# A change to a kernel

A Trainium2 kernel in raw Bass. Each change is traced through the code before it is run; then its result is given, and at the end why.

## The inputs

From the reference program:

~~~python
D_MODEL = 1024
BATCH = 1
SEQ = 512
DEPTH = 2
HEAD_DIM = 64
N_HEADS_A = 8
N_HEADS_B = 8
N_KV_HEADS_B = 2
DILATED_BRANCHES = ((128, 1), (512, 4), (2048, 16))
WINDOW_B = 128
REL_BUCKETS = 32
REL_MAX_DIST = 1024
N_REL_HEADS = N_HEADS_A + N_HEADS_B
D_ATTN_IN = (3 * N_HEADS_A + N_HEADS_B + 2 * N_KV_HEADS_B) * HEAD_DIM
D_ATTN_OUT = (N_HEADS_A + N_HEADS_B) * HEAD_DIM
RWKV_HEAD = 64
RWKV_HEADS = D_MODEL // RWKV_HEAD
DECAY_LORA = 64
AAA_LORA = 64
GATE_LORA = 128
D_FF = 4 * D_MODEL
N_ATTN_LAYERS = (DEPTH + 1) // 2
N_RWKV_LAYERS = DEPTH // 2
NORM_EPS = 1e-6
GN_EPS = 64e-5
NEG_INF = -1e30
F32 = jnp.float32
DEPTH_2 = 1
PLE_DIM = 256
S5_WIDTH = 512
S5_GROUP = 16
S5_GROUPS = S5_WIDTH // S5_GROUP
S5_STATE = 64
S5_DT_MIN = 1e-3
S5_DT_MAX = 1e-1
LRU_WIDTH = 1280
LRU_HEADS = 10
LRU_HEAD_DIM = LRU_WIDTH // LRU_HEADS
LRU_C = 8.0
CONV_WIDTH = 4
IN_COLS = 2 * S5_WIDTH + 2 * LRU_WIDTH + 2 * D_MODEL
_drawn_inputs = setup_inputs
def setup_inputs(seed=0):
    out = dict(first_inputs(seed))
    for name, value in second_inputs(seed + 1).items():
        if name != "x":
            out[name + "_2"] = value
    return out
def setup_inputs(seed=0):
    import zlib
    import numpy as np
    out = dict(_drawn_inputs(seed))
    spreads = {}
    factors = {'attn_sink': 8.0,
     'rk_gn_b': 4.613,
     'rk_w1': 5.709,
     'rk_w2': 6.013,
     's5_a_re_2': 64.0,
     's5_a_im_2': 37.576,
     's5_log_dt_2': 45.056,
     's5_b_re_2': 52.864,
     's5_b_im_2': 54.632,
     's5_c_re_2': 52.768,
     's5_c_im_2': 51.952,
     'conv_b_2': 5.697,
     'lru_b_a_2': 44.761,
     'lru_b_x_2': 8.0,
     'g_post_2': 2.849}
    for name, (base, spread) in spreads.items():
        noise = np.random.default_rng([zlib.crc32(name.encode()), seed]).standard_normal(out[name].shape)
        drawn = base * np.exp(spread * noise) if base else spread * noise
        out[name] = __import__('jax').numpy.asarray(drawn.astype(out[name].dtype))
    for name, factor in factors.items():
        out[name] = (out[name] * factor).astype(out[name].dtype)
    return out
~~~

## The kernel

This version passes the check below. Parts that the changes do not touch are left out, as marked.

~~~python
from contextlib import ExitStack
import numpy as np
import concourse.bass as bass
from concourse import mybir
P = 128
SEQ = 512
D = 1024
DT = D // P
FF = 4 * D
FT = FF // P
HEAD = 64
NORM_EPS = 1e-6
GN_EPS = 64e-5
NEG = -1e30
ARENA = 30800
UPB = 8
RING = 4
AHEAD = 2
BLOCK = UPB * P
CH = 64
NCH = SEQ // CH
LEVELS = 6
S5W, S5G, S5N = 512, 32, 64
ST = S5G * S5N // P
XT = S5W // P
LRUW = 1280
LT = LRUW // P
CONV = 4
# ... lines 29 to 35 left out
SINK_W = 3 * P + SEQ
# ... lines 37 to 66 left out
FIRST_BLOCK, FIRST_TILE, LAST_TILE, SPLIT_COUNT = plan()
# ... lines 68 to 151 left out
def program(nc, t, out):
    ctx = ExitStack()
    with ctx:
        def sb(name, width):
            return ctx.enter_context(nc.sbuf_tensor(name, [P, width], F32))
        sems = {}
        def sem(name):
            if name not in sems:
                sems[name] = ctx.enter_context(nc.semaphore(name))
            return sems[name]
        def rounded(name, buf, width, first=0, dtype=F32R):
# ... lines 163 to 171 left out
        sq = sb("sq", 2 * SEQ)
# ... lines 173 to 176 left out
        arena = sb("arena", ARENA)
        ps = ctx.enter_context(nc.psum_tensor("ps", [P, 8 * SEQ], F32))
        lines_dram = nc.dram_tensor("bias_lines", [16, 2 * SEQ], F32)
        tables_dram = nc.dram_tensor("s5_tables", [ST, P, 2 * SEQ], F32)
        top = [0]
        def take(width):
            a = arena[:, top[0]:top[0] + width]
            top[0] += width
            assert top[0] <= ARENA, top[0]
            return a
# ... lines 187 to 192 left out
        def bank(b, width=SEQ):
            return ps[:, b * SEQ:b * SEQ + width]
# ... lines 195 to 204 left out
        def const(name, i=0, width=P):
            return consts[:, CONSTS[name] + i * width:CONSTS[name] + (i + 1) * width]
# ... lines 207 to 211 left out
        def of_head(a, e):
            return a[e * HEAD:(e + 1) * HEAD, :]
        def chunks(a):
            return a.rearrange("p (c s) -> p c s", c=NCH)
        def columns_of_level(a, l, h):
# ... lines 217 to 222 stand in the diff
            0, 48, 56, 56 + ST, 56 + 2 * ST, 56 + 3 * ST, 56 + 4 * ST, 56 + 5 * ST, 56 + 6 * ST, 56 + 7 * ST]
        SP4, SP8 = 56 + 8 * ST, 56 + 8 * ST + LT
        def derived(at, n=1):
# ... lines 226 to 232 left out
        bias = [take(SINK_W) for _ in range(4)]
# ... lines 234 to 256 left out
        kk = take(DT * SEQ)
        kTr = take(DT * SEQ)
        r_mix_hi = rounded("r_mix_hi", arena, DT * SEQ, top[0])
        vTr = take(DT * SEQ)
# ... lines 261 to 263 left out
        pair0 = top[0]
# ... lines 265 to 271 left out
        of_u, of_ring, of_ring_hi = [[b[:, n * SEQ:(n + 1) * SEQ] for n in range(RING * BLOCK // SEQ)]
                                     for b in (u, ring, ring_hi_values)]
        over_mixes = [take(SEQ) for _ in range(2 * DT)]
        beside = [take(SEQ) for _ in range((ARENA - top[0]) // SEQ - 1)] + [spare[:, :]]
# ... lines 276 to 290 stand in the diff
                return (lambda per, c=0: i * per + c) if 0 <= i < DT else None
            for i in range(DT):
                body(i % 2, of_pair(i), of_pair(i - 1), of_pair(i + 1))
        def pair_tile(buf, n):
            return buf[:, bass.ds(n(SEQ), SEQ)]
        def pair_col(name, n, d=0):
            return cols[:, bass.ds(n(1, COLS[name] + d * DT), 1)]
# ... lines 298 to 347 left out
        y_ready, y_taken = sem("y_ready"), sem("y_taken")
# ... lines 349 to 351 left out
        def _(sp):
# ... lines 353 to 409 left out
            stream(FIRST_BLOCK["r"] + RING, FIRST_BLOCK["o"])
            with sp.Fori(1, DT) as i:
                sp.wait_ge(sem("z_ready"), i * 6)
# ... lines 413 to 419 stand in the diff
                sp.wait_ge(sem(f"table_stored_{n}"), 16 * ST // 2)
            sp.dma_start(s5b[:, :], t["s5_b"]).then_inc(sem("s5b_landed"), 16)
# ... lines 422 to 436 left out
        def _(pe):
# ... lines 438 to 630 left out
            def hidden_product(n, step, d, b):
                k = 2 * step + d
                rows = slice(d * HEAD, (d + 1) * HEAD) if step < 2 else slice(0, P)
                nc.tensor.matmul(bank(4 * d + b), lora2[rows, k * P:(k + 1) * P],
                                 [lo_w, lo_w, lo_a, lo_a, lo_g[0], lo_g[1]][k][rows, :],
                                 start=True, stop=True).then_inc(sem("z_ready"), 1)
# ... lines 637 to 640 left out
                    pe.wait_ge(sem("z_taken"), 2 * step)
# ... lines 642 to 683 left out
            def each_scored(d, F):
                for c in range(NCH):
                    for e in range(2):
                        rows, crossed, at = slice(e * HEAD, (e + 1) * HEAD), slice((1 - e) * HEAD, (2 - e) * HEAD), slice(c * CH, (c + 1) * CH)
                        chain = nc.tensor.matmul(B[d][crossed, at], F["al"][rows, at], F["be"][rows, at], start=True, stop=True)
                        if c == NCH - 1 and e == 1:
# ... lines 690 to 695 stand in the diff
                    for name, crossed in (("ka", False), ("be", True)):
                        for e in range(2):
                            rows, half = slice(e * HEAD, (e + 1) * HEAD), 1 - e if crossed else e
                            mm = nc.tensor.matmul(outs[e][half * HEAD:(half + 1) * HEAD, at], F[name][rows, at],
# ... lines 700 to 709 left out
            def out_variances(n):
                for d in range(2):
                    pe.wait_ge(sem("o_squared"), n(2, d + 1))
                    nc.tensor.matmul(O[d], const("head_sum"), dev[d], start=True, stop=True
                                     ).then_inc(sem("var_ready"), 1)
            def pair(parity, n, prev, nxt):
                F = feats[parity]
                def bonus_quarter(x, q):
# ... lines 718 to 755 stand in the diff
                            pe.wait_ge(sem("t_turned"), n(8, k - 1))
                        pe.wait_ge(sem("x_taken"), n(10, k + 1))
                        each_half(B[d], R[d]["TT"], R[d]["X"], l, 1 - d).then_inc(sem("dt_ready"), 1)
                        if nxt and l <= 2 and d == 0:
                            if l == 1:
                                pe.wait_ge(sem("lora2_landed"), nxt(16, 16))
                                pe.wait_ge(sem("masked_v"), n(6, 2))
                            else:
# ... lines 764 to 769 stand in the diff
                            else:
# ... lines 771 to 848 stand in the diff
                pe.wait_ge(sem("y_split"), x + 1)
# ... lines 850 to 917 left out
        def _(act):
# ... lines 919 to 922 left out
            def split_high(b, i=0, step=0):
                slot = slice(b % RING * BLOCK, (b % RING + 1) * BLOCK)
                act.wait_ge(landed[b % RING], i * (16 * step // RING) + 16 * (b // RING + 1))
                nc.scalar.activation(ring_hi[:, slot], ring[:, slot], ACT.Copy).then_inc(sem("weights_high"), 1)
# ... lines 927 to 1142 left out
            def kk_square(x):
                if x >= 2:
                    act.wait_ge(sem("kk_summed"), x - 1)
                nc.scalar.activation(sq[:, x % 2 * SEQ:(x % 2 + 1) * SEQ], tile(kTr, x), ACT.Square,
                                     scale=col("k_k", x)).then_inc(sem("kk_squared"), 1)
            def kk_root(x):
                act.wait_ge(sem("kk_clamped"), x + 1)
                nc.scalar.activation(tile(kk, x), tile(kk, x), ACT.Sqrt).then_inc(sem("kk_root"), 1)
            def feature(n, F, step, d, b=3):
# ... lines 1152 to 1158 stand in the diff
                                         ).then_inc(sem("z_taken"), 1)
                else:
                    nc.scalar.activation(F[d]["g"], z, ACT.Copy).then_inc(sem("z_taken"), 1)
            def features(n, F, step, b=3):
                for d in range(2):
                    feature(n, F, step, d, b)
            def decays(n, F, d):
                act.wait_ge(sem("decay_scanned"), n(2, d + 1))
                nc.scalar.activation(F[d]["ka"], F[d]["ro"], ACT.Exp, scale=DECAY).then_inc(sem("decays_ready"), 1)
                act.wait_ge(sem("decays_ready"), n(4, 2 * d + 1))
                nc.scalar.activation(F[d]["ro"], F[d]["ro"], ACT.Exp, scale=-DECAY).then_inc(sem("decays_ready"), 1)
# ... lines 1170 to 1214 left out
            def taken(dst, src, name):
                nc.scalar.activation(dst, src, ACT.Copy).then_inc(sem(name), 1)
# ... lines 1217 to 1225 left out
            def y_high(n):
                act.wait_ge(sem("pair_done"), n(1, 1))
                nc.scalar.activation(pair_tile(y_hi, n), pair_tile(rT, n), ACT.Copy).then_inc(sem("y_high"), 1)
# ... lines 1229 to 1236 stand in the diff
                        half, made = [columns_of_level(a, l, 1 - d) for a in (R[d]["X"], bank(4 * d))]
                        taken(half, made, "x_taken")
# ... lines 1239 to 1285 stand in the diff
            take_out("o", 5, kTr, splits=AHEAD)
            mlp(1, 6)
# ... lines 1288 to 1387 left out
        def _(dve):
# ... lines 1389 to 1650 left out
            def ends(a, d):
                return chunks(a)[:, :, CH - 1] if d == 0 else chunks(a)[:, :, 0]
# ... lines 1653 to 1659 stand in the diff
                dve.wait_ge(sem("z_taken"), n(6, 3 + d))
                TS(F[d]["kd"], F[d]["be"], pair_col("k_a", n), der[:, bass.ds(n(1, OMKA), 1)], ALU.mult, ALU.add
                   ).then_inc(sem("kd_factor"), 1)
            def decayed_kk(n, F, ends_at, d):
                r = F[d]
                to, at, first = [(slice(1, CH), slice(0, CH - 1), 0), (slice(0, CH - 1), slice(1, CH), CH - 1)][d]
                al, by = chunks(r["al"]), chunks(pair_tile(kk, n))
                dve.wait_ge(sem("decays_ready"), n(4, 2 * (d + 1)))
                V_.tensor_copy(ends_at[d], ends(r["ro"], d)).then_inc(sem("p_end_ready"), 1)
# ... lines 1669 to 1671 left out
            def decayed_r(n, F, d):
                dve.wait_ge(sem("p_end_ready"), n(2, d + 1))
                dve.wait_ge(sem("al_ready"), n(2, d + 1))
                TT(F[d]["ro"], F[d]["ro"], pair_tile(rT, n), ALU.mult).then_inc(sem("features_v"), 1)
            def bonus_terms(n, F, d):
                r = F[d]
                dve.wait_ge(sem("features_p"), n(2, d + 1))
# ... lines 1679 to 1697 stand in the diff
                STT(out=o_sb[d], in0=o_sb[d], scalar=pair_col("gn_b", n), in1=F[d]["g"], op0=ALU.add, op1=ALU.mult
                    ).then_inc(sem("dir_gated"), 1)
            def out_summed(n):
                dve.wait_ge(sem("dir_gated"), n(2, 2))
                TT(pair_tile(rT, n), o_sb[0], o_sb[1], ALU.add).then_inc(sem("pair_done"), 1)
            def y_low(n):
                dve.wait_ge(sem("y_high"), n(1, 1))
                TT(pair_tile(y_lo, n), pair_tile(rT, n), pair_tile(y_hi, n).bitcast(F32), ALU.subtract
                   ).then_inc(sem("y_split"), 1)
# ... lines 1707 to 1720 stand in the diff
                        k = 2 * (l - 1) + d
                        dve.wait_ge(sem("dt_ready"), n(10, k + 1))
                        old, new, own = [columns_in_chunks(a, l, 1 - d) for a in
                                         (chunks(R[d]["T"]), chunks(bank(4 * d + 1)), mask("level", (1 - d) * LEVELS + l))]
                        V_.copy_predicated(old, own.bitcast(mybir.dt.int32), new).then_inc(sem("t_updated"), 1)
# ... lines 1726 to 1787 stand in the diff
            for d in range(2):
                kd_factor(first, feats[0], d)
# ... lines 1790 to 1907 left out
        def _(pool):
# ... lines 1909 to 1933 left out
            split_stream(FIRST_BLOCK["up0a"], FIRST_BLOCK["r"])
# ... lines 1935 to 1974 stand in the diff
            split_stream(FIRST_BLOCK["o"], FIRST_BLOCK["w_in"])
            pool.wait_ge(y_ready, FIRST_TILE["w_in"])
            G.memset(lrux.rearrange("p (t n) -> p t n", t=LT)[:, :, 0:CONV - 1], 0.0).then_inc(sem("conv_zeroed"), 1)
# ... lines 1978 to 2019 left out
    both = lambda w: np.concatenate([w[0, 0], w[0, 1]], axis=1)
# ... lines 2021 to 2024 left out
    parts = {"qk": units(qk), "v": units(v), "attn_out": units(wo),
             "lora_w": units(both(a["rk_w1"])), "lora_a": units(both(a["rk_a1"])), "lora_g": units(both(a["rk_g1"])),
             "r": units(a["rk_w_r"][0]), "k": units(a["rk_w_k"][0]), "rv": units(a["rk_w_v"][0]), "o": units(a["rk_w_o"][0]),
             "w_in": np.stack([w_in[IN_COLUMN[name] + x] for name, x in IN_TILES]), "glu": units(glu), "w_bs": units(a["w_bs_2"][0]), "lru": lru,
             "w_bl": units(a["w_bl_2"][0]), "w_out": units(a["w_out_2"][0]), "ple": units(a["w_ple_2"][0]),
             "gate": units(a["w_ple_gate_2"][0])}
    half = FF // 2
    for n in range(2):
        for part, at in (("a", slice(0, half)), ("b", slice(half, FF))):
# ... lines 2034 to 2042 left out
        half = slice(64 * d, 64 * d + 64)
# ... lines 2044 to 2062 left out
        j, n, rows = g // 2, S5N * (g % 2), g * 16 % P
# ... lines 2064 to 2080 left out
~~~

## The check

Each version is built for the chip and then run in the instruction-level simulator with its race detector on. The run must end, and the outputs must be finite and agree with the reference within bounds. A version can fail by a data race, a semaphore race, a deadlock, NaN or inf, wrong values, a read of memory that it has not written, or a refusal by the build. The simulator fills memory that was never written with NaN and refuses most reads of bytes that still belong to an earlier tile. The race detector takes semaphore waits and drains, with what follows from them, as order. Queue order serves between TensorE's matmuls and transposes, except in the row-tile case below; on another engine it does not order a compute instruction's write after an earlier compute instruction's read, whatever the distance. It also counts as data races, when nothing orders them, two engines on one PSUM bank and 32-partition quadrant, reads included; two matmuls from different row tiles of one tiling mode into one bank and quadrant; and two Pool instructions in which different Q7 cores both read or both write the same 16 partitions, the cores being counted from each operand's start partition. A wait on an engine's compute instruction covers its earlier compute instructions. Most reads of SBUF or PSUM bytes last written under another tensor's name are refused, padding included.

## Change 1, to the kernel above

~~~diff
--- before.py
+++ after.py
@@ -217,6 +217,8 @@
             return a.rearrange("p (b h w) -> p b h w", h=2, w=1 << l)[:, :, h, :]
         def columns_in_chunks(a, l, h):
             return a.rearrange("p c (b h w) -> p c b h w", h=2, w=1 << l)[:, :, :, h, :]
+        def parts(d):
+            return ps[:, 4 * d * SEQ:(4 * d + 2) * SEQ].rearrange("p (c x s) -> p c x s", c=NCH, x=2)
         def mask(name, i):
             return const(name, i, CH).unsqueeze(1).to_broadcast([P, NCH, CH])
         MU0, OMKA, DT_, X_, TH_, MAG, PHH, PHL, ZRE, ZIM = [
@@ -276,15 +278,15 @@
         FEATURES = ["al", "ro", "ka", "be", "kd", "g"]
         homes = [of_u + of_ring_hi[4:], of_ring_hi[0:4] + over_mixes[0:8]]
         feats = [[{name: home[6 * d + n] for n, name in enumerate(FEATURES)} for d in range(2)] for home in homes]
-        R = [{name: over_mixes[8 + 4 * d + n] for n, name in enumerate(["Ma", "M0", "M1", "T"])} for d in range(2)]
+        R = [{"T": over_mixes[12 + d], "L": of_ring[4 + d], "X": of_ring[6 + d], "TT": of_ring[d]} for d in range(2)]
+        o_sb, dev = beside[2:4], beside[4:6]
+        joined = [arena[:, pair0 + (8 + 2 * d) * SEQ:pair0 + (10 + 2 * d) * SEQ].rearrange("p (n s) -> p n s", n=2)
+                  for d in range(2)]
         for d in range(2):
-            for n, name in enumerate(["L", "TT"]):
-                R[d][name] = of_ring[2 * d + n]
-            R[d]["X"] = of_ring[4 + d]
-        w_sb, *s_sb_rw = [[beside[0][:, (2 * k + d) * CH:(2 * k + d + 1) * CH] for d in range(2)] for k in range(3)]
-        v_st, v_u = beside[1], [sq[:, e * SEQ:(e + 1) * SEQ] for e in range(2)]
-        o_sb, dev = beside[2:4], beside[4:6]
-        st_p = [take(CH) for _ in range(2)]
+            R[d]["Ma"], R[d]["alT"] = over_mixes[8 + 2 * d], over_mixes[9 + 2 * d]
+            R[d]["M0"], R[d]["M1"] = [over_mixes[14:16], beside[0:2]][d]
+            R[d]["Q"], R[d]["step"], R[d]["S"] = R[d]["Ma"], R[d]["alT"], R[d]["T"]
+        v_u = [[sq[:, e * SEQ:(e + 1) * SEQ] for e in range(2)], of_ring[2:4]]
         p_end = [[take(NCH) for _ in range(2)] for _ in range(2)]
         def over_pairs(body):
             def of_pair(i):
@@ -413,7 +415,9 @@
                 load_lora2(i)
             sp.wait_ge(sem("t_updated"), 10 * DT)
             b0, t0 = FIRST_BLOCK["w_in"], FIRST_TILE["w_in"]
-            stream(FIRST_BLOCK["o"], b0 + RING)
+            stream(FIRST_BLOCK["o"], FIRST_BLOCK["o"] + 2)
+            sp.wait_ge(sem("o_ready_rw"), 2 * DT)
+            stream(FIRST_BLOCK["o"] + 2, b0 + RING)
             sp.wait_ge(y_ready, t0)
             sp.wait_ge(sem("sq_used"), means_before(9))
             for n in range(2):
@@ -690,6 +694,25 @@
                             chain.then_inc(sem("scores_ready"), 1)
                         direct = nc.tensor.matmul(C[d][rows, at], F["ka"][rows, at], F["al"][rows, at], start=True, stop=True)
                 direct.then_inc(sem("scores_ready"), 1)
+            def each_turned_al(d, F, v=None):
+                for c in range(NCH):
+                    for e in range(2):
+                        rows, crossed, at = slice(e * HEAD, (e + 1) * HEAD), slice((1 - e) * HEAD, (2 - e) * HEAD), slice(c * CH, (c + 1) * CH)
+                        if v is not None:
+                            mm = nc.tensor.matmul(O[0][rows, at], v[rows, at], const("center", 0, CH)[rows, :], start=True, stop=True)
+                            if c == NCH - 1 and e == 1:
+                                mm.then_inc(sem("scores_ready"), 1)
+                        mm = nc.tensor.matmul(A[d][crossed, at], F["al"][rows, at], const("eye", 0, CH)[rows, :], start=True, stop=True)
+                mm.then_inc(sem("scores_ready"), 1)
+            def last_inner(d):
+                for c in range(NCH):
+                    for e in range(2):
+                        rows, crossed, at = slice(e * HEAD, (e + 1) * HEAD), slice((1 - e) * HEAD, (2 - e) * HEAD), slice(c * CH, (c + 1) * CH)
+                        mm = nc.tensor.matmul(A[d][rows, at], R[d]["L"][rows, at], R[d]["T"][rows, at], start=True, stop=True)
+                        if c == NCH - 1 and e == 1:
+                            mm.then_inc(sem("x_ready"), 1)
+                        mm = nc.tensor.matmul(C[d][crossed, at], R[d]["Ma"][rows, at], v_u[0][e][rows, at], start=True, stop=True)
+                mm.then_inc(sem("inner_ready"), 1)
             def each_stacked(outs, F, b, whole=True):
                 for c in range(NCH):
                     at = slice(c * CH, (c + 1) * CH)
@@ -718,38 +741,41 @@
                     at = slice(q * P, (q + 1) * P)
                     if q == 0:
                         pe.wait_ge(sem("bonus_terms"), n(2, x + 1))
-                        if nxt:
-                            pe.wait_ge(sem("z_taken"), nxt(6, 5 + x))
+                        pe.wait_ge(sem("inner_added"), n(4, 1 + x))
                     for e in range(2):
                         rows = slice(e * HEAD, (e + 1) * HEAD)
                         mm = nc.tensor.matmul(C[x][rows, at], const("head_sum")[rows, rows], F[x]["kd"][rows, at], start=True, stop=True)
                     if q == 3:
                         mm.then_inc(sem("bonus_ready"), 1)
-                def quarter(j, half):
-                    if 2 <= j < 6:
-                        bonus_quarter(j // 2 - 1, 2 * (j % 2) + half)
                 if prev:
                     pe.wait_ge(sem("bonus_done"), prev(2, 2))
+                else:
+                    pe.wait_ge(sem("z_taken"), n(6, 6))
                 for d in range(2):
                     pe.wait_ge(sem("features_v"), n(2, d + 1))
                     pe.wait_ge(sem("features_p"), n(2, d + 1))
                     each_scored(d, F[d])
                 if prev:
-                    out_variances(prev)
+                    pe.wait_ge(sem("o_copied"), prev(2, 1))
+                each_turned_al(0, F[0], pair_tile(vTr, n))
+                each_turned_al(1, F[1])
                 for l in range(1, LEVELS):
                     for d in range(2):
                         k = 2 * (l - 1) + d
                         if l == 1:
                             pe.wait_ge(sem("l_copied"), n(2, d + 1))
-                        if l == 1:
                             pe.wait_ge(sem("t_started"), n(2, d + 1))
+                            pe.wait_ge(sem("inner_taken"), n(6, 1 + d))
                         else:
                             pe.wait_ge(sem("t_updated"), n(10, k - 1))
-                        each(A[d], R[d]["L"], R[d]["T"]).then_inc(sem("x_ready"), 1)
-                        if l == 5 and d == 0:
-                            pe.wait_ge(sem("v_staged"), n(1, 1))
-                            pe.wait_ge(sem("turned"), n(4, 2))
-                            each_turned(O[0], v_st, "center").then_inc(sem("scores_ready"), 1)
+                        if l < LEVELS - 1:
+                            each(A[d], R[d]["L"], R[d]["T"]).then_inc(sem("x_ready"), 1)
+                        else:
+                            pe.wait_ge(sem("turned"), n(4, 2 * d + 1))
+                            last_inner(d)
+                    if nxt and l == LEVELS - 1:
+                        pe.wait_ge(sem("turned"), n(4, 2))
+                        hidden_product(nxt, 2, 0, 3)
                     for d in range(2):
                         k = 2 * (l - 1) + d
                         if l > 1:
@@ -764,6 +790,9 @@
                                 pe.wait_ge(sem("z_taken"), nxt(6, 2))
                             for other in range(2):
                                 hidden_product(nxt, l - 1, other, 2)
+                        if prev and l == 1 and d == 1:
+                            pe.wait_ge(sem("v_turned"), n(1, 1))
+                            out_variances(prev)
                         if l == 3:
                             if nxt:
                                 pe.wait_ge(sem("z_taken"), nxt(6, 4))
@@ -771,78 +800,99 @@
                                 pe.wait_ge(sem("masked_v"), n(6, 2))
                             if prev:
                                 pe.wait_ge(sem("deviation"), prev(2, d + 1))
+                            else:
+                                pe.wait_ge(sem("v_turned"), n(1, 1))
                             each_stacked([C[d], O[d]], F[d], F[d]["ro"]).then_inc(sem("scores_ready"), 1)
                         if l == 4:
                             pe.wait_ge(sem("masked_v"), n(6, 2 * d + 4))
                             each_stacked([C[d], O[d]], F[d], const("eye", 0, CH), False
                                          ).then_inc(sem("scores_ready"), 1)
-                    if nxt and l == 5:
-                        for d in range(2):
-                            pe.wait_ge(sem("turned"), n(4, 2 * d + 2))
-                            hidden_product(nxt, 2, d, 2)
-                pe.wait_ge(sem("turned"), n(4, 4))
-                pe.wait_ge(sem("v_turned"), n(1, 1))
-                for j in range(NCH):
-                    for d in range(2):
-                        k = 2 * j + d
-                        c = j if d == 0 else NCH - 1 - j
-                        at = slice(c * CH, (c + 1) * CH)
+                if nxt:
+                    pe.wait_ge(sem("turned"), n(4, 4))
+                    hidden_product(nxt, 2, 1, 3)
+                def of_step(j, d):
+                    c = j if d == 0 else NCH - 1 - j
+                    return c, slice(c * CH, (c + 1) * CH)
+                def state_added(j, d, alone):
+                    _, at = of_step(j, d)
+                    for e in range(2):
+                        mm = nc.tensor.matmul(B[d][e * HEAD:(e + 1) * HEAD, at], F[d][("ka", "be")[e]][:, at], v_u[d][e][:, at],
+                                              start=True, stop=alone)
+                    return mm
+                def outputs(j, d):
+                    _, at = of_step(j, d)
+                    for e in range(2):
+                        rows = slice(e * HEAD, (e + 1) * HEAD)
                         if j:
-                            pe.wait_ge(sem("state_ready"), n(14, k - 1))
+                            nc.tensor.matmul(O[d][rows, at], R[d]["S"][rows, at], F[d]["ro"][rows, at], start=True, stop=False)
+                    for e in range(2):
+                        rows = slice(e * HEAD, (e + 1) * HEAD)
+                        mm = nc.tensor.matmul(O[d][rows, at], v_u[d][e][:, at], R[d][("M0", "M1")[e]][:, at],
+                                              start=j == 0, stop=True)
+                    return mm
+                for d in range(2):
+                    pe.wait_ge(sem("t_updated"), n(10, 2 * (LEVELS - 2) + d + 1))
+                    pe.wait_ge(sem("inner_taken"), n(6, 3 + d))
+                    for j in range(NCH):
+                        c, at = of_step(j, d)
+                        for e in range(2):
+                            crossed = slice((1 - e) * HEAD, (2 - e) * HEAD)
+                            mm = nc.tensor.matmul(ps[crossed, 4 * d * SEQ + c * 2 * CH:4 * d * SEQ + (c + 1) * 2 * CH],
+                                                  R[d]["T"][crossed, at], joined[d][crossed, :, at], start=True, stop=True)
+                    mm.then_inc(sem("inner_ready"), 1)
+                for d in range(2):
+                    pe.wait_ge(sem("inner_taken"), n(6, 5 + d))
+                    pe.wait_ge(sem("turned"), n(4, 2 * d + 2))
+                    for j in range(1, NCH - 1):
+                        _, at = of_step(j, d)
                         for e in range(2):
                             rows, crossed = slice(e * HEAD, (e + 1) * HEAD), slice((1 - e) * HEAD, (2 - e) * HEAD)
-                            if j == 0:
-                                mm = nc.tensor.matmul(A[d][crossed, 0:CH], R[d]["Ma"][rows, at], v_u[e][rows, at],
-                                                      start=True, stop=True)
-                            else:
-                                mm = nc.tensor.matmul(A[d][crossed, 0:CH], F[d]["al"][rows, at], s_sb_rw[j % 2][d][rows, :],
-                                                      start=False, stop=True)
-                        mm.then_inc(sem("w_ready"), 1)
-                    quarter(j, 0)
+                            mm = nc.tensor.matmul(C[d][rows, at], R[d]["Q"][crossed, at], F[d][("ka", "be")[e]][crossed, at],
+                                                  start=True, stop=True)
+                    mm.then_inc(sem("inner_ready"), 1)
+                pe.wait_ge(sem("v_copied"), n(1, 1))
+                for d in range(2):
+                    pe.wait_ge(sem("u_taken"), n(2, d + 1))
+                    pe.wait_ge(sem("u_taken_too"), n(2, d + 1))
+                    state_added(0, d, True).then_inc(sem("s_ready_rw"), 1)
+                for d in range(2):
+                    for j in range(1, NCH):
+                        _, at = of_step(j, d)
+                        for e in range(2):
+                            rows, crossed = slice(e * HEAD, (e + 1) * HEAD), slice((1 - e) * HEAD, (2 - e) * HEAD)
+                            mm = nc.tensor.matmul(A[d][rows, at], R[d]["Q"][crossed, at], R[d][("M0", "M1")[e]][crossed, at],
+                                                  start=True, stop=True)
+                    mm.then_inc(sem("inner_ready"), 1)
+                if nxt:
+                    pe.wait_ge(sem("z_taken"), nxt(6, 6))
+                for j in range(1, NCH):
+                    if j < NCH - 1:
+                        for d in range(2):
+                            state_added(j, d, False)
+                    if j == 1:
+                        for d in range(2):
+                            outputs(0, d)
                     for d in range(2):
-                        k = 2 * j + d
-                        c = j if d == 0 else NCH - 1 - j
-                        at = slice(c * CH, (c + 1) * CH)
-                        if j == 0:
-                            pe.wait_ge(sem("t_updated"), n(10, 2 * (LEVELS - 2) + d + 1))
-                        pe.wait_ge(sem("w_taken"), n(16, k + 1))
+                        _, at = of_step(j, d)
+                        pe.wait_ge(sem("state_ready"), n(14, 2 * (j - 1) + d + 1))
+                        if j == NCH - 1:
+                            continue
+                        if j == 1:
+                            pe.wait_ge(sem("inner_added"), n(4, 1 + d))
                         for e in range(2):
                             rows = slice(e * HEAD, (e + 1) * HEAD)
-                            mm = nc.tensor.matmul(A[d][rows, CH:2 * CH], R[d]["T"][rows, at], w_sb[d][rows, :],
-                                                  start=True, stop=True)
-                        mm.then_inc(sem("u_ready"), 1)
-                    if j:
-                        for d in range(2):
-                            c = j if d == 0 else NCH - 1 - j
-                            at = slice(c * CH, (c + 1) * CH)
-                            for e in range(2):
-                                rows = slice(e * HEAD, (e + 1) * HEAD)
-                                nc.tensor.matmul(O[d][rows, at], s_sb_rw[j % 2][d][rows, :], F[d]["ro"][rows, at],
-                                                 start=True, stop=False)
-                    quarter(j, 1)
+                            mm = nc.tensor.matmul(B[d][rows, at], R[d]["step"][rows, at], R[d]["S"][rows, at], start=False, stop=True)
+                        mm.then_inc(sem("s_ready_rw"), 1)
                     for d in range(2):
-                        k = 2 * j + d
-                        c = j if d == 0 else NCH - 1 - j
-                        at = slice(c * CH, (c + 1) * CH)
-                        pe.wait_ge(sem("u_taken"), n(16, k + 1))
-                        pe.wait_ge(sem("u_taken_too"), n(16, k + 1))
-                        if j < NCH - 1:
-                            for e in range(2):
-                                mm = nc.tensor.matmul(B[d][e * HEAD:(e + 1) * HEAD, 0:CH], F[d][("ka", "be")[e]][:, at],
-                                                      v_u[e][:, at], start=True, stop=True)
-                            mm.then_inc(sem("s_ready_rw"), 1)
-                        for e in range(2):
-                            mm = nc.tensor.matmul(O[d][e * HEAD:(e + 1) * HEAD, at], v_u[e][:, at], R[d][("M0", "M1")[e]][:, at],
-                                                  start=j == 0, stop=True)
-                        mm.then_inc(sem("o_ready_rw"), 1)
-                    if j < NCH - 1:
-                        for d in range(2):
-                            c = j + 1 if d == 0 else NCH - 2 - j
-                            at = slice(c * CH, (c + 1) * CH)
-                            for e in range(2):
-                                rows, crossed = slice(e * HEAD, (e + 1) * HEAD), slice((1 - e) * HEAD, (2 - e) * HEAD)
-                                nc.tensor.matmul(A[d][crossed, 0:CH], R[d]["Ma"][rows, at], v_u[e][rows, at],
-                                                 start=True, stop=False)
+                        if j == 2:
+                            pe.wait_ge(sem("inner_added"), n(4, 3 + d))
+                        if j > 1:
+                            outputs(j - 1, d)
+                    if j < 5:
+                        bonus_quarter((j - 1) // 2, 2 * ((j - 1) % 2))
+                        bonus_quarter((j - 1) // 2, 2 * ((j - 1) % 2) + 1)
+                for d in range(2):
+                    outputs(NCH - 1, d).then_inc(sem("o_ready_rw"), 1)
             over_pairs(pair)
             out_variances(last)
             def last_outputs(x):
@@ -1152,7 +1202,7 @@
                 act.wait_ge(sem("z_ready"), n(6, 2 * step + d + 1))
                 z = bank(4 * d + b)
                 if step == 0:
-                    nc.scalar.activation(F[d]["al"], z, ACT.Sigmoid, bias=pair_col("w0", n, d)
+                    nc.scalar.activation(F[d]["ka"], z, ACT.Sigmoid, bias=pair_col("w0", n, d)
                                          ).then_inc(sem("z_taken"), 1)
                 elif step == 1:
                     nc.scalar.activation(F[d]["be"], z, ACT.Sigmoid, bias=pair_col("a0", n, d)
@@ -1229,8 +1279,11 @@
             def pair(parity, n, prev, nxt):
                 F, G = feats[parity], feats[1 - parity]
                 for d in range(2):
-                    act.wait_ge(sem("scores_ready"), n(9, 2 * d + 1))
+                    act.wait_ge(sem("scores_ready"), n(11, 2 * d + 1))
                     taken(R[d]["L"], bank(4 * d + 1), "l_copied")
+                for d in range(2):
+                    act.wait_ge(sem("scores_ready"), n(11, 6 + d))
+                    taken(R[d]["alT"], bank(4 * d), "inner_taken")
                 for l in range(1, LEVELS):
                     for d in range(2):
                         act.wait_ge(sem("x_ready"), n(10, 2 * (l - 1) + d + 1))
@@ -1239,47 +1292,57 @@
                     if nxt and l <= 2:
                         features(nxt, G, l - 1, 2)
                     if prev and l == 2:
+                        nc.scalar.preload_act_table_set("natural_log_exp_and_others")
                         out_logs(prev)
                     if prev and l == 3:
                         out_inverses(prev)
+                    if nxt and l == 3:
+                        decays(nxt, G, 0)
                     if l == 4:
                         for d in range(2):
-                            act.wait_ge(sem("scores_ready"), n(9, 7 + d))
+                            act.wait_ge(sem("scores_ready"), n(11, 10 + d))
                             taken(F[d]["ka"], bank(4 * d + 2), "turned")
                             taken(F[d]["be"], bank(4 * d + 3), "turned")
-                    if l == 5:
-                        act.wait_ge(sem("scores_ready"), n(9, 9))
-                        for e in range(2):
-                            ins = nc.scalar.activation(of_head(v_u[e], e), of_head(bank(3), e), ACT.Copy)
-                        ins.then_inc(sem("v_turned"), 1)
-                    if nxt and l in (3, 4):
-                        decays(nxt, G, l - 3)
-                for j in range(NCH):
+                for d in range(2):
+                    act.wait_ge(sem("inner_ready"), n(8, 1 + d))
+                    taken(R[d]["Ma"], bank(4 * d + 2), "inner_taken")
+                if nxt:
                     for d in range(2):
-                        act.wait_ge(sem("w_ready"), n(16, 2 * j + d + 1))
-                        taken(w_sb[d], bank(4 * d, CH), "w_taken")
+                        if prev:
+                            act.wait_ge(sem("dir_gated"), prev(2, d + 1))
+                        feature(nxt, G, 2, d, 3)
+                for d in range(2):
+                    act.wait_ge(sem("inner_ready"), n(8, 3 + d))
+                    taken(chunks(R[d]["Q"]), parts(d)[:, :, 1, :], "inner_taken")
+                for d in range(2):
+                    nc.scalar.activation(chunks(v_u[d][1])[0:HEAD], parts(d)[0:HEAD, :, 0, :], ACT.Copy).then_inc(sem("u_taken_too"), 1)
+                for j in range(NCH - 1):
                     for d in range(2):
                         c = j if d == 0 else NCH - 1 - j
-                        act.wait_ge(sem("u_ready"), n(16, 2 * j + d + 1))
-                        nc.scalar.activation(v_u[1][0:HEAD, c * CH:(c + 1) * CH], bank(4 * d, 2 * CH)[0:HEAD, CH:2 * CH], ACT.Copy
-                                             ).then_inc(sem("u_taken_too"), 1)
-                    if nxt and j < 2:
-                        if prev:
-                            act.wait_ge(sem("dir_gated"), prev(2, j + 1))
-                        feature(nxt, G, 2, j, 2)
-                    if prev and j == 4:
+                        to = c + 1 if d == 0 else c - 1
+                        act.wait_ge(sem("s_ready_rw"), n(14, 2 * j + d + 1))
+                        if j == 0:
+                            act.wait_ge(sem("p_end_ready"), n(2, d + 1))
+                        nc.scalar.activation(R[d]["S"][:, to * CH:(to + 1) * CH], bank(4 * d + 1)[:, c * CH:(c + 1) * CH], ACT.Identity,
+                                             scale=p_end[parity][d][:, c:c + 1]).then_inc(sem("state_ready"), 1)
+                    if nxt and j == 0:
+                        decays(nxt, G, 1)
+                    if prev and j == 3:
                         y_high(prev)
-                    if not nxt and j in (3, 5):
-                        split_high(FIRST_BLOCK["o"] + j // 4)
+                    if nxt and nxt(1) < DT - 1 and j == NCH - 2:
+                        nc.scalar.preload_act_table_set("sigmoid_and_others")
+                    if not nxt and j in (4, 5):
+                        split_high(FIRST_BLOCK["o"] + j - 4)
                 if prev:
                     act.wait_ge(sem("pair_done"), n(1))
                 for d in range(2):
-                    act.wait_ge(sem("o_ready_rw"), n(16, 15 + d))
+                    act.wait_ge(sem("o_ready_rw"), n(2, d + 1))
                     taken(o_sb[d], bank(4 * d + 3), "o_copied")
                 for d in range(2):
                     act.wait_ge(sem("o_copied"), n(2, d + 1))
                     nc.scalar.activation(dev[d], o_sb[d], ACT.Square).then_inc(sem("o_squared"), 1)
             over_pairs(pair)
+            nc.scalar.preload_act_table_set("natural_log_exp_and_others")
             out_logs(last)
             out_inverses(last)
             y_high(last)
@@ -1653,7 +1716,7 @@
             def decay_sums(n, F, d):
                 r = F[d]
                 dve.wait_ge(sem("z_taken"), n(6, 1 + d))
-                src, dst = (r["al"], r["ro"]) if d == 0 else (r["al"][:, ::-1], r["ro"][:, ::-1])
+                src, dst = (r["ka"], r["ro"]) if d == 0 else (r["ka"][:, ::-1], r["ro"][:, ::-1])
                 V_.tensor_tensor_scan(dst, const("carry", 0, SEQ), src, 0.0, ALU.mult, ALU.add
                                       ).then_inc(sem("decay_scanned"), 1)
             def kd_factor(n, F, d):
@@ -1679,19 +1742,19 @@
                 STT(out=r["kd"], in0=r["kd"], scalar=pair_col("r_k", n), in1=pair_tile(rT, n), op0=ALU.mult,
                     op1=ALU.mult).then_inc(sem("bonus_terms"), 1)
             def masked_outputs(n, d):
-                dve.wait_ge(sem("scores_ready"), n(9, 5 + d))
+                dve.wait_ge(sem("scores_ready"), n(11, 8 + d))
                 for name, b in (("M0", 2), ("M1", 3)):
                     TT(chunks(R[d][name]), chunks(bank(4 * d + b)), mask("incl", d), ALU.mult).then_inc(sem("masked_v"), 1)
             def out_bonus(n, F, d):
                 dve.wait_ge(sem("bonus_ready"), n(2, d + 1))
-                TT(F[d]["kd"], pair_tile(vTr, n), bank(4 * d + 2), ALU.mult).then_inc(sem("bonus_done"), 1)
+                TT(F[d]["al"], pair_tile(vTr, n), bank(4 * d + 2), ALU.mult).then_inc(sem("bonus_done"), 1)
             def out_scaled(n, d):
                 dve.wait_ge(sem("deviation_inverse"), n(2, d + 1))
                 TT(o_sb[d], o_sb[d], dev[d], ALU.mult).then_inc(sem("o_scaled"), 1)
             def out_with_bonus(n, F, d):
                 dve.wait_ge(sem("o_scaled"), n(2, d + 1))
                 dve.wait_ge(sem("bonus_done"), n(2, d + 1))
-                STT(out=o_sb[d], in0=o_sb[d], scalar=pair_col("gn_w", n), in1=F[d]["kd"], op0=ALU.mult, op1=ALU.add
+                STT(out=o_sb[d], in0=o_sb[d], scalar=pair_col("gn_w", n), in1=F[d]["al"], op0=ALU.mult, op1=ALU.add
                     ).then_inc(sem("with_bonus"), 1)
             def out_gated(n, F, d):
                 dve.wait_ge(sem("with_bonus"), n(2, d + 1))
@@ -1707,14 +1770,18 @@
             def pair(parity, n, prev, nxt):
                 F, G = feats[parity], feats[1 - parity]
                 for d in range(2):
-                    dve.wait_ge(sem("l_copied"), n(2, d + 1))
+                    dve.wait_ge(sem("scores_ready"), n(11, 2 * d + 1))
                     dve.wait_ge(sem("tt_filled"), n(2, d + 1))
                     V_.copy_predicated(chunks(R[d]["TT"]), mask("level", d * LEVELS).bitcast(mybir.dt.int32),
                                        chunks(bank(4 * d + 1))).then_inc(sem("tt_started"), 1)
                     dve.wait_ge(sem("tt_started"), n(2, d + 1))
                     V_.transpose(R[d]["T"], R[d]["TT"]).then_inc(sem("t_started"), 1)
-                for d in range(2):
-                    dve.wait_ge(sem("scores_ready"), n(9, 2 * d + 2))
+                dve.wait_ge(sem("scores_ready"), n(11, 5))
+                for e in range(2):
+                    ins = V_.tensor_copy(of_head(v_u[0][e], e), of_head(bank(3), e))
+                ins.then_inc(sem("v_turned"), 1)
+                for d in range(2):
+                    dve.wait_ge(sem("scores_ready"), n(11, 2 * d + 2))
                     TT(chunks(R[d]["Ma"]), chunks(bank(4 * d + 2)), mask("strict", d), ALU.mult).then_inc(sem("masked_v"), 1)
                 for l in range(1, LEVELS):
                     for d in range(2):
@@ -1726,62 +1793,53 @@
                         if l < LEVELS - 1:
                             dve.wait_ge(sem("t_updated"), n(10, k + 1))
                             V_.transpose(R[d]["TT"], R[d]["T"]).then_inc(sem("t_turned"), 1)
-                        if nxt and l <= 2 and d == 1:
-                            decay_sums(nxt, G, l - 1)
-                        if l == 3 and d == 0:
+                        if (l, d) == (1, 0):
                             bonus_terms(n, F, 0)
+                        if nxt and (l, d) == (1, 1):
+                            decay_sums(nxt, G, 0)
+                        if (l, d) == (2, 0):
                             bonus_terms(n, F, 1)
-                        if l == 3 and d == 1:
+                        if nxt and (l, d) == (2, 1):
+                            decay_sums(nxt, G, 1)
+                        if nxt and (l, d) == (3, 0):
+                            kd_factor(nxt, G, 0)
+                            kd_factor(nxt, G, 1)
+                        if (l, d) == (3, 1):
                             masked_outputs(n, 0)
-                        if l == 4 and d == 0:
+                        if (l, d) == (4, 0):
                             masked_outputs(n, 1)
-                        if prev and l == 4:
-                            out_scaled(prev, d)
-                            out_with_bonus(prev, G, d)
-                        if prev and l == 4 and d == 1:
-                            out_gated(prev, G, 0)
-                        if prev and l == 5 and d == 0:
-                            out_gated(prev, G, 1)
-                for j in range(NCH):
-                    for d in range(2):
-                        dve.wait_ge(sem("u_ready"), n(16, 2 * j + d + 1))
-                        c = j if d == 0 else NCH - 1 - j
-                        V_.tensor_copy(v_u[0][HEAD:P, c * CH:(c + 1) * CH], bank(4 * d, 2 * CH)[HEAD:P, CH:2 * CH]
-                                       ).then_inc(sem("u_taken"), 1)
-                    if j == NCH - 1:
-                        break
-                    for d in range(2):
-                        k = 2 * j + d
-                        c = j if d == 0 else NCH - 1 - j
-                        decay = p_end[parity][d][:, c:c + 1]
-                        dve.wait_ge(sem("s_ready_rw"), n(14, k + 1))
-                        new, added = s_sb_rw[(j + 1) % 2][d], bank(4 * d + 1, CH)
-                        if j == 0:
-                            ins = TS(new, added, decay, None, ALU.mult)
-                        else:
-                            dve.wait_ge(sem("state_decayed"), n(12, k - 1))
-                            ins = STT(out=new, in0=added, scalar=decay, in1=st_p[d], op0=ALU.mult, op1=ALU.add)
-                        ins.then_inc(sem("state_ready"), 1)
-                    if j < NCH - 2:
-                        for d in range(2):
-                            k = 2 * j + d
-                            c = j if d == 0 else NCH - 1 - j
-                            nxt_c = c + 1 if d == 0 else c - 1
-                            dve.wait_ge(sem("state_ready"), n(14, k + 1))
-                            TS(st_p[d], s_sb_rw[(j + 1) % 2][d], p_end[parity][d][:, nxt_c:nxt_c + 1], None, ALU.mult
-                               ).then_inc(sem("state_decayed"), 1)
-                    if nxt and j < 2:
-                        kd_factor(nxt, G, j)
-                    if prev and j == 1:
-                        out_summed(prev)
-                    if j in (3, 5):
-                        out_bonus(n, F, j // 2 - 1)
-                    if nxt and j in (2, 3):
-                        decayed_kk(nxt, G, p_end[1 - parity], j - 2)
-                    if nxt and j in (4, 5):
-                        decayed_r(nxt, G, j - 4)
-                    if prev and j == 6:
-                        y_low(prev)
+                        if prev and (l, d) == (4, 1):
+                            for x in range(2):
+                                out_scaled(prev, x)
+                            for x in range(2):
+                                out_with_bonus(prev, G, x)
+                        if prev and l == 5:
+                            out_gated(prev, G, d)
+                for d in range(2):
+                    dve.wait_ge(sem("inner_ready"), n(8, 3 + d))
+                    V_.tensor_copy(chunks(v_u[d][0])[HEAD:P], parts(d)[HEAD:P, :, 0, :]).then_inc(sem("u_taken"), 1)
+                eye = const("eye", 0, CH).unsqueeze(1).to_broadcast([P, NCH - 2, CH])
+                for d in range(2):
+                    dve.wait_ge(sem("inner_ready"), n(8, 5 + d))
+                    TT(chunks(R[d]["step"])[:, 1:NCH - 1], chunks(bank(4 * d + 2))[:, 1:NCH - 1], eye, ALU.add
+                       ).then_inc(sem("inner_added"), 1)
+                for d in range(2):
+                    dve.wait_ge(sem("inner_ready"), n(8, 7 + d))
+                    used = slice(1, NCH) if d == 0 else slice(0, NCH - 1)
+                    ro = chunks(F[d]["ro"])[:, used]
+                    TT(ro, ro, chunks(bank(4 * d))[:, used], ALU.add).then_inc(sem("inner_added"), 1)
+                if prev:
+                    out_summed(prev)
+                if nxt:
+                    decayed_kk(nxt, G, p_end[1 - parity], 0)
+                    decayed_r(nxt, G, 0)
+                out_bonus(n, F, 0)
+                if nxt:
+                    decayed_kk(nxt, G, p_end[1 - parity], 1)
+                    decayed_r(nxt, G, 1)
+                out_bonus(n, F, 1)
+                if prev:
+                    y_low(prev)
             first, last = (lambda per, c=0: c), (lambda per, c=0: (DT - 1) * per + c)
             for d in range(2):
                 decay_sums(first, feats[0], d)
@@ -1935,40 +1993,35 @@
             for name in ("r", "k"):
                 for x in range(DT):
                     split_low(FIRST_BLOCK[name] + x)
-            def stage_v(n):
-                G.tensor_copy(v_st, pair_tile(vTr, n)).then_inc(sem("v_staged"), 1)
-            def features(n, F, step):
-                for d in range(2):
-                    r = F[d]
-                    if step == 0:
-                        pool.wait_ge(sem("kd_factor"), n(2, d + 1))
-                        G.tensor_tensor(r["kd"], r["kd"], pair_tile(kTr, n), ALU.mult).then_inc(sem("kd_ready"), 1)
-                        G.tensor_tensor(r["be"], r["be"], pair_tile(kk, n), ALU.mult).then_inc(sem("rate_kk"), 1)
-                    else:
-                        pool.wait_ge(sem("decays_ready"), n(4, 2 * (d + 1)))
-                        pool.wait_ge(sem("rate_kk"), n(2, d + 1))
-                        G.tensor_tensor(r["be"], r["be"], r["ka"], ALU.mult).then_inc(sem("be_ready"), 1)
-                        pool.wait_ge(sem("be_ready"), n(2, d + 1))
-                        pool.wait_ge(sem("kd_ready"), n(2, d + 1))
-                        G.tensor_tensor(r["ka"], r["ka"], r["kd"], ALU.mult).then_inc(sem("features_p"), 1)
+            def features(n, F, d):
+                r = F[d]
+                pool.wait_ge(sem("kd_factor"), n(2, d + 1))
+                G.tensor_tensor(r["kd"], r["kd"], pair_tile(kTr, n), ALU.mult).then_inc(sem("kd_ready"), 1)
+                G.tensor_tensor(r["be"], r["be"], pair_tile(kk, n), ALU.mult).then_inc(sem("rate_kk"), 1)
+                pool.wait_ge(sem("decays_ready"), n(4, 2 * (d + 1)))
+                pool.wait_ge(sem("rate_kk"), n(2, d + 1))
+                G.tensor_tensor(r["be"], r["be"], r["ka"], ALU.mult).then_inc(sem("be_ready"), 1)
+                pool.wait_ge(sem("be_ready"), n(2, d + 1))
+                pool.wait_ge(sem("kd_ready"), n(2, d + 1))
+                G.tensor_tensor(r["ka"], r["ka"], r["kd"], ALU.mult).then_inc(sem("features_p"), 1)
             def units(d):
                 eye = const("eye", 0, CH).unsqueeze(1).to_broadcast([P, NCH, CH])
                 G.tensor_copy(chunks(R[d]["TT"]), eye).then_inc(sem("tt_filled"), 1)
             def pair(parity, n, prev, nxt):
+                pool.wait_ge(sem("v_turned"), n(1, 1))
+                for e in range(2):
+                    ins = G.tensor_copy(of_head(v_u[1][e], e), of_head(v_u[0][e], e))
+                ins.then_inc(sem("v_copied"), 1)
                 if nxt:
+                    features(nxt, feats[1 - parity], 0)
                     for d in range(2):
                         pool.wait_ge(sem("dt_ready"), n(10, 9 + d))
                         units(d)
-                    features(nxt, feats[1 - parity], 0)
                     features(nxt, feats[1 - parity], 1)
-                    pool.wait_ge(sem("scores_ready"), n(9, 9))
-                    stage_v(nxt)
             first = lambda per, c=0: c
             pool.wait_ge(sem("kk_ready"), DT)
             features(first, feats[0], 0)
             features(first, feats[0], 1)
-            pool.wait_ge(y_taken, FIRST_TILE["o"])
-            stage_v(first)
             for d in range(2):
                 units(d)
             over_pairs(pair)
~~~

### Trace

1. The diff, in order.
 - `parts(d)`: banks 4d and 4d+1 as 8 chunks × 2 × 64.
 - Buffers: R gets new homes (T, L, X, TT, Ma, alT, M0/M1 pairs); Q, step and S alias Ma, alT and T; `joined[d]`; v_u becomes two pairs; w_sb, s_sb_rw, v_st and st_p go.
 - SP: the `o` stream is split, its rest behind `o_ready_rw` 2·DT.
 - PE: `each_turned_al`, `last_inner`, variances moved, and a composed-transition chunk recurrence in place of w/u steps.
 - ACT: sigmoid into "ka", alT copy, Q copy, u head, state scaling, table preloads.
 - DVE: v copy, step and ro additions, bonus into "al", a new order.
 - Pool: v copy to `v_u[1]`, features per d.

2. Buffers. over_mixes has 16 tiles; feats[1] takes 0 to 7. Ma/alT take 8, 9 for d=0 and 10, 11 for d=1; T takes 12, 13; M0/M1 of d=0 take 14, 15, and of d=1 beside[0:2]. of_ring has RING·BLOCK/SEQ = 8 tiles: TT 0, 1; v_u[1] 2, 3; L 4, 5; X 6, 7. `joined[d]` must be (M0, M1) or (Ma, alT). If over_mixes starts at pair0, tiles 8, 9 are Ma and alT of d=0, and 10, 11 those of d=1. The lines between pair0 and over_mixes are left out, but the operand `joined[d][crossed, :, at]`, a stack [u | Q], agrees with T·(Ma·v, alT) as 2 × 64 columns. The inner product writes x=0 to u and x=1 to Q, as `parts` reads.

3. Does the early `o` stream hit the new ring homes? Block size 1024 columns is two tiles. Blocks o+0 and o+1 land in slots FIRST_BLOCK["o"]%4 and the next. If slots 0, 1 they cover tiles 0 to 3: TT and v_u[1]. The stream waits `t_updated` 10·DT, the end of inversion in the last pair. v_u[1] at tiles 2, 3 is live through the recurrence. If the slots are 2, 3, tiles 4 to 7 (L, X) are dead by then. The block number follows from counts: qk, v, attn_out, MLP, lora, r, k, rv. D×D matrix: 8 tiles × 8 units = 64 units = 8 blocks, one per tile. qk is 1024 columns in A plus 512 and 128 in B; v has 512+128 = 640. Column total D_ATTN_IN 2304 = 18 tiles = 18 blocks; attn_out 8; each MLP 64 blocks; lora 64+64+128 per direction, doubled: 1+1+2 = 4 blocks; r, k, rv 24. Total 18+8+64+4+24 = 118, and 118%4 = 2. So o begins at slot 2, tiles 4 to 7, if those parts precede it in this order. Then the first two blocks overwrite L and X only.

4. L and X reads in the last pair. `t_updated` 10 comes after DVE reads the dt product for l=5, d=1, which needs X d=1; PE d=0 is earlier. L's last readers are `last_inner` matmuls, which produce x_ready before dt. The `Ma` product matmuls interleave with them but do not touch L. So the SP wait covers both. `split_high` at j=4, 5 writes ring_hi slots 2, 3, which are of_ring_hi tiles 4 to 7: feats[0] begins `of_u + of_ring_hi[4:]`. The last pair is 7, parity 1, whose F is feats[1] in `of_ring_hi[0:4] + over_mixes`. G = feats[0] belongs to prev = 6. Its g and al in those tiles are read by out_gated(prev), l=5 of pair 7, done. of_u has how many tiles: 8, so feats[0] = u 0..7 plus ring_hi 4..7; d=1 names 6..11: kd and g are homes 10, 11 = ring_hi 6, 7; ka, be are ring_hi 4, 5. out_gated reads g of d=1 at 11, before t_updated of (5,1)? Order in the loop: l=5 d=0 update, gated 0, d=1 update, gated 1 after `t_updated`. ACT's writes at j=4 wait on state_ready chains through PE's `inner_added`, a DVE increment after gated 1. ACT observes s_ready_rw at j≥1, which PE signals after `inner_added`. Ordered.

5. PE counts. scores_ready per pair: each_scored gives 2 per d (4), v turned 5, al 6 and 7, stacked ro 8, 9, stacked eye 10, 11. Consumers use 5, 6+d, 8+d, 10+d, multiple 11. Matches. inner_ready: last_inner 2, joined 2, C products 2, A products 2 = 8; consumers 1+d, 3+d, 5+d, 7+d. inner_taken: alT 2, Ma 2, Q 2 = 6. inner_added: step 2, ro 2 = 4. s_ready_rw: 2 + 6·2 = 14; state_ready 7·2 = 14. masked_v remains 2+4 = 6; order Ma first. o_ready_rw 2 per pair; 2·DT total fits the SP wait.

6. Bank for v turned: O[0], bank 3. A first pair's PE waits `z_taken` n(6,6); later pairs wait `o_copied` prev(2,1), the bank-3 reader. Bank 7 is first written by each_stacked at l=3 d=1 or hidden_product(…,1,3) later; variances use O[d], which needs o_squared (after both o_copied). out_variances comes after v_turned. Bank 3 readers: DVE v copy done. Closed. Hidden product step 2 d=0 in bank 3 at l=5 waits turned 2, the ACT read of bank 3; DVE's masked M1 read of bank 3 came before the eye stack by masked_v 4. PE in O[d] at outputs(0,d) waits z_taken nxt(6,6). Without nxt, turned waits remain. Closed.

7. Does `out_variances` collide with bank 7's old read? O[1] was read by o_copied 2, before o_squared 2. ACT reads variances in out_logs at l=2 and PE overwrites at l=3 after `deviation`. Ordered as named.

8. A[d] in each_turned_al: banks 0 and 4. Previous readers: in prior pair, ro additions read bank(4d) before inner_added 3+d, awaited. each_scored writes B, C; C holds bonus, awaited. B[d] was read by state scaling; the last state_ready 14 is awaited at j=NCH-1 before `continue`. Closed. First level products in A wait inner_taken 1+d.

9. C[d] at last_inner: bank 4d+2, last read by "turned" 2d+1, awaited. Then C products, after inner_taken 5+d > 3+d, so Ma's copy is read. Bonus after inner_added 1+x; C is free. `joined` product writes A and B; A last read x_taken for l=5 (awaited before dt); B last read t_updated. Good. ACT's Q copy and DVE/ACT u copies on banks 4d and 4d+1: ACT reads parts [all partitions, x=1], then u rows 0 to 64; DVE reads u rows 64 to 128. Nothing orders DVE's copy after ACT's Q copy: DVE waits `inner_ready` 3+d, exactly the same increment as ACT's Q copy. Both then read banks 4d, 4d+1 in quadrants 2 and 3.

10. Is a partition split in place for Q? `parts(d)[:, :, 1, :]` spans all 128 partitions, hence quadrants 0 to 3 of both banks; DVE's `parts(d)[HEAD:P, :, 0, :]` spans quadrants 2 and 3. Different columns do not help: the Trainium skill (PSUM page) states that two engines on one bank and quadrant collide, reads against reads and disjoint columns included. The check names the same.

11. Could an indirect order exist? DVE's preceding work: t_updated of (5,1), out_gated(prev). Neither waits on inner_taken 5 or 6. No DVE wait names inner_taken, and ACT's Q copy waits only inner_ready 3+d before it; features step 2 wait dir_gated, earlier than DVE's copy. ACT does not wait u_taken. So the two reads for d=0 are unordered in every pair.

12. Remaining places. step aliasing alT: the joined product reads alT before inner_ready 5+d. S aliases T: state writes follow s_ready_rw, after the joined matmuls. ACT's l_copied and DVE's copy_predicated on bank 4d+1 likewise: DVE formerly waited `l_copied`; now it waits `scores_ready` 2d+1, the same as ACT's read of that bank. Both read all quadrants of bank 1 with no order between them: a second instance, met earlier, at the first pair's start.

13. Weighing: the removed `l_copied` wait is the first fault, on bank 1 with pair 0. ACT's copy into L and DVE's copy_predicated into TT both start from one PE increment; `tt_filled` is early. No printed wait orders them in either direction. The joined parts reads repeat the same pattern. The forecast is a PSUM bank conflict reported as a data race.

Verdict before the run: it fails with a data race (chance of passing: 6 in 100).

### Result

The version failed with a data race.

~~~text
PsumBankConflict: PSUM bank conflict (core 0): DVE READ(ps) and the earlier Activation READ(ps) both use PSUM bank 1, partitions 0-31, and nothing orders them: the earlier instruction is Activation instruction #528 and engine DVE is only synchronized with Activation instructions through #527.
Prior Instruction I-16791 : ACT Activation wait:S[scores_ready]>=1 out=[dt.float32@ring_set+2048:[[4096, 128], [1, 512]]] in=[dt.float32@ps_set+512:[[4096, 128], [1, 512]], 0, 1, 0] func=ActivationFunctionType.Copy  update:S[l_copied]++1
Current Instruction I-20322 : DVE CopyPredicated wait:S[tt_filled]>=1 out=[dt.float32@ring_set:[[4096, 128], [1, 512]]] in=[dt.int32@consts_set+1672:[[2440, 128], [0, 8], [1, 64]], dt.float32@ps_set+512:[[4096, 128], [1, 512]]]  update:S[tt_started]++1
~~~

## Trying a fix

Steps 12 and 13 found it: bank 1, partitions 0-31, `l_copied` (#528) against `tt_started`, DVE synchronized through #527. Steps 9 to 11 found the `parts` pair. Step 8 missed a third: `state_added(j, d, False)` precedes the wait for ACT's `state_ready` read of bank 4d+1.

~~~diff
--- before.py
+++ after.py
@@ -869,4 +869,5 @@
                     if j < NCH - 1:
                         for d in range(2):
+                            pe.wait_ge(sem("state_ready"), n(14, 2 * (j - 1) + d + 1))
                             state_added(j, d, False)
                     if j == 1:
@@ -1771,5 +1772,5 @@
                 F, G = feats[parity], feats[1 - parity]
                 for d in range(2):
-                    dve.wait_ge(sem("scores_ready"), n(11, 2 * d + 1))
+                    dve.wait_ge(sem("l_copied"), n(2, d + 1))
                     dve.wait_ge(sem("tt_filled"), n(2, d + 1))
                     V_.copy_predicated(chunks(R[d]["TT"]), mask("level", d * LEVELS).bitcast(mybir.dt.int32),
@@ -1817,5 +1818,5 @@
                             out_gated(prev, G, d)
                 for d in range(2):
-                    dve.wait_ge(sem("inner_ready"), n(8, 3 + d))
+                    dve.wait_ge(sem("inner_taken"), n(6, 5 + d))
                     V_.tensor_copy(chunks(v_u[d][0])[HEAD:P], parts(d)[HEAD:P, :, 0, :]).then_inc(sem("u_taken"), 1)
                 eye = const("eye", 0, CH).unsqueeze(1).to_broadcast([P, NCH - 2, CH])
~~~

`l_copied` and `inner_taken` 5+d each follow ACT's read and imply its PE wait. The added `state_ready` wait puts ACT's read of bank 4d+1 before the next `start=True` write. No count changes, and no wait closes a cycle: ACT reaches each increment without the later DVE or PE work. The remaining risk is a fault in left-out lines, such as the place of `joined`, or a bank pair not recounted here. Chance of passing: 77 in 100.

The patched version failed with a data race.

~~~text
RaceCondition: Serialization hazard (Pool instruction with Q7 core 0 reading SBUF partitions 64-79 then Pool instruction with Q7 core 4 reading SBUF partitions 64-79): the earlier instruction is Pool instruction #141 and engine Pool is only synchronized with Pool instructions through #139 when the current instruction issues; two Q7 cores both reading, or both writing, the same 16 SBUF partitions at the same time can corrupt data and hang the Pool engine (seen on trn2 hardware). Make the Pool engine wait for the earlier instruction's completion before it issues the current one.
Earlier instruction:
I-22758 :  PL TensorCopy out=[dt.float32@ring_set+263680:[[4096, 64], [1, 512]]] in=[dt.float32@sq_set+66048:[[1024, 64], [1, 512]]]  update:S[v_copied]++1
Current instruction:
[cut]
~~~

### A second try, on top of the first

The bank conflict of the first try is gone from the message, and a fault that it hid now shows. The earlier Pool instruction #141 is the `e == 1` `G.tensor_copy` into `v_u[1]`: it starts at partition 64, so core 0 serves 64-79. The current instruction is cut; it reads 64-79 with core 4, as one starting at partition 0 does. The next printed ones are the full-height products in `features(nxt, feats[1 - parity], 0)`. They wait for `kd_factor`, which DVE raises without waiting for `v_copied`, so Pool is known only through #139. The change set this off by adding half-height copies. A repair can make Pool wait for #141, as the message asks. Directly after the increment it serves `features`, `units` and, after the last pair, `split_stream`. The copies' own start is covered: `v_turned` follows Pool's earlier `features_p` or `tt_filled`.

~~~diff
--- before.py
+++ after.py
@@ -2014,4 +2014,5 @@
                     ins = G.tensor_copy(of_head(v_u[1][e], e), of_head(v_u[0][e], e))
                 ins.then_inc(sem("v_copied"), 1)
+                pool.wait_ge(sem("v_copied"), n(1, 1))
                 if nxt:
                     features(nxt, feats[1 - parity], 0)
~~~

The wait covers both half-height copies, since a wait on an engine's compute instruction covers its earlier compute instructions, so every full-height Pool instruction follows them. The two copies read and write different halves, so they need no wait between them. `v_copied` rises once per pair, matching `n(1, 1)`, and depends only on `v_turned`, so no deadlock arises. The run stopped in a first pair, so the later recurrence, its aliases and `joined` remain unproved. Chance of passing: 74 in 100.

The patched version passed the check.

The run confirms that the three waits and the Pool wait together pass; it did not run on a chip. Each wait cures an unordered pair in the printed lines, though the `inner_taken` and `state_ready` waits answer no message and no run tested either alone. Given up are the overlap of DVE's `copy_predicated` with ACT's copy into `L`, of DVE's `u_taken` copies with ACT's Q copies, of `state_added` with ACT's scaling, and of Pool's half-height copies with `features`.

## Why change 1 failed

Two rules decide the runs, both stated by the check. Two engines on one PSUM bank and quadrant must be ordered, reads included; before the change DVE's wait for `l_copied`, ACT's own completion, gave that order. Two Pool instructions in which different Q7 cores read the same 16 partitions must be ordered too, the cores being counted from the operand's start partition. Before the change the Pool work printed in `pair` was full-height, so each core kept its own partitions.

A chip would be at risk of wrong data too. The Trainium skill's PSUM page reports that overlapping ScalarE and VectorE reads of one bank and quadrant raise `PSUM_COLLISION` and mostly return wrong data. Here one increment releases both whole-bank reads; not run on a chip.

The trace in hindsight. The forecast was right. Step 12 decided it with "DVE formerly waited `l_copied`; now it waits `scores_ready` 2d+1, the same as ACT's read of that bank"; step 13 ranked it first, and the message names that pair.

The trace did not foresee the Pool fault of the second message: step 1 lists "v copy to `v_u[1]`", and no later step counts the Q7 cores of its half-height copies.

Step 6 is false in "Bank 7 is first written by each_stacked at l=3 d=1": with a `prev`, `out_variances(prev)` writes `O[1]`, bank 7, already at l = 1. Its ordering still holds, since `o_squared` follows `o_copied`.

Step 4 is false in "Its g and al in those tiles are read by out_gated(prev)": in `feats[0]` the two `al` tiles are homes 0 and 6, both in `of_u`, and `out_with_bonus` reads them. Only `g` of d = 1 is both in those tiles and read by `out_gated`, so the ordering found there still holds.

Step 2 is false in calling the operand `joined[d][crossed, :, at]` "a stack [u | Q]": with the placement that the step assumes, the operand holds Ma·v and alT, and [u | Q] is its product with T.

The second pair, steps 9 to 11, is not shown by any run; the patched version orders it. Step 8 looks at the bank's hand-over to the next pair only, and not at `state_added(j, d, False)` against ACT's scaling inside the recurrence, which no message shows either. Step 2's placement of `joined` and step 3's block total rest on left-out lines, and step 7 takes `deviation` by name. The pass contradicts none of these and proves none of them by itself.

To carry over. When a change moves a PSUM reader's wait from another reader's completion to the producer's increment, check whether the old wait was also what kept two engines off the same bank and quadrant. When a change adds Pool instructions whose operands start at another partition than those of their neighbours, check that a wait orders any two in which different Q7 cores both read, or both write, the same 16 partitions.
